# Two-layer block with RWKV scan, latent attention, Fourier mixing and FFN

A Trainium2 kernel in raw Bass, and a series of changes to it. Each change is traced through the code, then its result is given.

The kernel runs stages, each in its own `nc.Block()`, with separate instruction streams for the tensor, vector, scalar, gpsimd and sync engines over the residual `X`, the normalised `H`, the weight ring `RING`, the scratch area `WORK` and the eight PSUM banks of `BANK`. A `Signal` wraps a semaphore: `mark` attaches one increment to an instruction and adds to `made`, a wait asks for `base + k`, and `Signal.end_stage()` adds `made` to `base`. `scan` walks four 64-token chunks per segment in a `Fori` loop for two directions, using four PSUM banks per direction, with `Signal.trips = N` so that one `mark` counts for all four trips. The other stages are unrolled: weights arrive in four ring slots, matmuls fill banks, the scalar and vector engines empty them, and the gpsimd engine helps to combine the results in `WORK`, all behind waits. `merge` gates three branches into `MERGE`: the vector engine multiplies, and the gpsimd engine adds the second and third branch.

## The inputs

The reference program's inputs, by name, type and shape:

~~~text
x: float32 [1, 256, 1024]
c: float32 [1, 1024]
ctx: float32 [1, 256, 1024]
c_ctx: float32 [1024]
w_mod: float32 [2, 1024, 6144]
b_mod: float32 [2, 6144]
g_norm1: float32 [2, 1024]
w_in: float32 [2, 1024, 6048]
mu_prev: float32 [2, 1920]
mu_next: float32 [2, 1920]
w0: float32 [2, 2, 512]
w2: float32 [2, 2, 64, 512]
a0: float32 [2, 2, 512]
a2: float32 [2, 2, 64, 512]
k_k: float32 [2, 512]
k_a: float32 [2, 512]
r_k: float32 [2, 8, 64]
g2: float32 [2, 128, 512]
gn_w: float32 [2, 512]
gn_b: float32 [2, 512]
w_rwkv_o: float32 [2, 512, 1024]
g_cq: float32 [2, 384]
g_ckv: float32 [2, 128]
w_uq: float32 [2, 384, 768]
w_ukv: float32 [2, 128, 1024]
g_qn: float32 [2, 96]
g_kn: float32 [2, 96]
w_mla_o: float32 [2, 512, 1024]
w_fno: float32 [2, 512, 1024]
w_out: float32 [2, 1024, 1024]
g_norm2: float32 [2, 1024]
w_ffn_in: float32 [2, 1024, 5632]
w_ffn_out: float32 [2, 2816, 1024]
~~~

## The kernel

This version passes the check below. Parts that the changes do not touch are left out, as marked.

~~~python
from contextlib import ExitStack
import concourse.bass as bass
import numpy as np
from concourse import mybir
FP32 = mybir.dt.float32
ACT = mybir.ActivationFunctionType
ALU = mybir.AluOpType
AX = mybir.AxisListType
P = 128
D = 1024
DT = D // P
SEQ = 256
CTX = 256
TOK = CTX + SEQ
DEPTH = 2
GRID_W = 64
HEADS = 8
HD = 64
PAIRS = HEADS // 2
WIDTH = HEADS * HD
NDIR = 2
Z_R, Z_K, Z_V, Z_W, Z_A, Z_G = 0, 4, 8, 12, 13, 14
Z_TILES = 15
N_RWKV_IN = Z_TILES * P
QK_NOPE, QK_ROPE = 64, 32
QK = QK_NOPE + QK_ROPE
VH = 64
Q_LORA, KV_LORA = 384, 128
ROPE_AXIS = QK_ROPE // 2
N_MLA_IN = Q_LORA + KV_LORA + QK_ROPE
C_MLA = N_RWKV_IN
C_FNO = C_MLA + N_MLA_IN
C_GATE = C_FNO + WIDTH
N_IN = C_GATE + 3 * D
FFN = ((8 * D + 3 * 256 - 1) // (3 * 256)) * 256
FT = FFN // P
RMS_EPS = 1e-6
GN_EPS = 64e-5
KAPPA = float(np.exp(-0.5))
CHUNK = 64
SEG_CHUNKS = SEQ // CHUNK
LEVELS = 6
SLOTS = 4
SLOT = 2048
VEC_ROWS = [("g_norm1", 8), ("g_norm2", 8), ("mu_prev", 15), ("mu_next", 15), ("w0", 8), ("a0", 8),
            ("k_k", 4), ("k_a", 4), ("r_k", 4), ("gn_w", 4), ("gn_b", 4), ("g_cq", 3), ("g_ckv", 1)]
VEC_AT = {}
# ... lines 48 to 51 left out
N_VEC = _n
N_BMOD = 6 * DT
# ... lines 54 to 98 left out
class Signal:
    trips = 1
    every = []
    def __init__(self, ctx, nc, name):
        self.sem = ctx.enter_context(nc.semaphore(name))
# ... lines 104 to 106 left out
    def mark(self, ins):
        self.made += Signal.trips
        return ins.then_inc(self.sem, 1)
    def __call__(self, k):
        return self.sem, self.base + k
    @staticmethod
    def end_stage():
        for s in Signal.every:
            s.base += s.made
            s.made = 0
# ... lines 117 to 122 left out
def build_in(ctx, nc, ins, out, debug):
    def sb(name, shape):
        return ctx.enter_context(nc.sbuf_tensor(name, shape, FP32))
    def sig(name):
        return Signal(ctx, nc, name)
    X = sb("X", [P, DT, TOK])
    H = sb("H", [P, DT, TOK])
    RING = sb("RING", [P, SLOTS, SLOT])
    WORK_N = 27648
    WORK = sb("WORK", [P, WORK_N])
# ... lines 133 to 155 left out
    BANK = ctx.enter_context(nc.psum_tensor("BANK", [P, 8, 512], FP32))
# ... lines 157 to 169 left out
    slot_full = [ctx.enter_context(nc.semaphore(f"slot_full_{s}")) for s in range(SLOTS)]
# ... lines 171 to 194 left out
    consts_in = ctx.enter_context(nc.semaphore("consts_in"))
    rows_in = ctx.enter_context(nc.semaphore("rows_in"))
    small_in = ctx.enter_context(nc.semaphore("small_in"))
    out_stored = ctx.enter_context(nc.semaphore("out_stored"))
# ... lines 199 to 207 left out
    evacuated = sig("evacuated")
    first_cut = sig("first_cut")
    gate_ready = sig("gate_ready")
    merged = sig("merged")
    def stage():
        return nc.Block()
    waits_passed = {e: ctx.enter_context(nc.semaphore(f"waits_passed_{e}")) for e in ("pe", "dve", "pool")}
    def hold(eng, name="pe"):
        eng.sem_inc(waits_passed[name], 1)
    rows_loaded = {"n": 0}
    tokens_in = carve(WORK, 0, 4, D)
    with stage() as block:
        @block.sync
        def _(sp):
            sp.dma_start(tokens_in[:, 0:2], ins["ctx"][0].rearrange("(t p) d -> p t d", p=P)).then_inc(consts_in, 16)
            sp.dma_start(tokens_in[:, 2:4], ins["x"][0].rearrange("(t p) d -> p t d", p=P)).then_inc(consts_in, 16)
            sp.dma_start(ident[:], ins["ident"]).then_inc(consts_in, 16)
# ... lines 225 to 232 left out
        @block.gpsimd
        def _(pool):
            nc.gpsimd.memset(ones[:], 1.0)
            nc.gpsimd.memset(chunk_start[:], 1.0).then_inc(pool_sig.sem, 1)
            pool_sig.made += 1
            pool.wait_ge(*pool_sig(1))
            nc.gpsimd.memset(chunk_start[:].rearrange("p (c t) -> p c t", t=CHUNK)[:, :, 0:1], 0.0)
        @block.tensor
        def _(pe):
            pe.wait_ge(consts_in, 16 * 11)
            for k in range(DT):
                for t in range(4):
                    last = nc.tensor.transpose(BANK[:, k, t * P:(t + 1) * P], tokens_in[:, t, k * P:(k + 1) * P], ident[:])
                rows_turned.mark(last)
            pe.wait_ge(*turned_out(1))
            rows_turned.mark(nc.tensor.transpose(BANK[:, 0, 0:2 * DT], c_rows[:], ident[0:2 * DT, 0:2 * DT]))
        @block.vector
        def _(dve):
            for k in range(DT):
                dve.wait_ge(*rows_turned(k + 1))
                turned_out.mark(nc.vector.tensor_copy(X[:, k], BANK[:, k]))
        @block.scalar
        def _(act):
            act.wait_ge(*rows_turned(DT + 1))
            nc.scalar.activation(silu_c[:].rearrange("p k s -> p s k"),
                                 BANK[:, 0, 0:2 * DT].rearrange("p (s k) -> p s k", s=2), ACT.Silu)
# ... lines 259 to 261 left out
    def modulation(l):
# ... lines 263 to 265 left out
        with stage() as block:
            @block.sync
            def _(sp):
                loads.issue(sp, lambda i: slot_used(i + 1))
            @block.gpsimd
            def _(pool):
                pool.dma_start(vec_rows[0:N_BMOD, 0, :], ins["b_mod"][l].rearrange("(k p) -> k p", p=P)).then_inc(rows_in, 16)
                for name, k in VEC_ROWS:
                    at = VEC_AT[name][0]
                    src = ins[name][l]
                    if len(src.shape) == 2:
                        src = src.rearrange("a b -> (a b)")
                    pool.dma_start(vec_rows[at:at + k, 1, :], src.rearrange("(k p) -> k p", p=P)).then_inc(rows_in, 16)
                pool.dma_start(w2_sb[:], ins["w2"][l].rearrange("d r c -> (d r) c")).then_inc(small_in, 16)
                pool.dma_start(a2_sb[:], ins["a2"][l].rearrange("d r c -> (d r) c")).then_inc(small_in, 16)
                pool.dma_start(g2_sb[:], ins["g2"][l]).then_inc(small_in, 16)
                pool.dma_start(g_head[:, 0:1], ins["g_qn"][l].rearrange("(a b) -> a b", b=1)).then_inc(small_in, 16)
                pool.dma_start(g_head[:, 1:2], ins["g_kn"][l].rearrange("(a b) -> a b", b=1)).then_inc(small_in, 16)
                pool.wait_ge(small_in, 16 * 5 * (l + 1))
            @block.tensor
            def _(pe):
                pe.wait_ge(rows_in, 16 * (n0 + len(VEC_ROWS) + 1))
                rows_turned.mark(nc.tensor.transpose(BANK[:, 0, 0:N_BMOD], vec_rows[0:N_BMOD, 0, :], ident[0:N_BMOD, 0:N_BMOD]))
                rows_turned.mark(nc.tensor.transpose(BANK[:, 1, 0:N_VEC], vec_rows[0:N_VEC, 1, :], ident[0:N_VEC, 0:N_VEC]))
                for i in range(3 * DT):
                    w = loads.arrived(pe, i)
                    for m in (2 * i, 2 * i + 1):
                        for k in range(DT):
                            last = nc.tensor.matmul(BANK[:, 2, 2 * m:2 * m + 2], w[:, k, (m % 2) * P:(m % 2 + 1) * P],
                                                    silu_c[:, k], start=(k == 0), stop=(k == DT - 1))
                    slot_used.mark(last)
            @block.vector
            def _(dve):
# ... lines 299 to 308 left out
                nc.vector.tensor_scalar(mu_self[:], mu_self[:], -1.0, 1.0, ALU.mult, ALU.add)
                dve.wait_ge(*slot_used(3 * DT))
                flat = mod[:].rearrange("p q k s -> p (q k) s")
                dve_sig.mark(nc.vector.tensor_tensor(flat, BANK[:, 2, 0:2 * N_BMOD].rearrange("p (m s) -> p m s", s=2),
                                                     bmod[:].unsqueeze(2).to_broadcast([P, N_BMOD, 2]), ALU.add))
                dve.wait_ge(*dve_sig(5))
                for which, dst, g in ((1, scale_1, "g_norm1"), (4, scale_2, "g_norm2")):
                    at = VEC_AT[g][0]
                    dve_sig.mark(nc.vector.tensor_scalar(dst[:], mod[:, which], 1.0, None, ALU.add))
                    dve.wait_ge(*dve_sig(6 if which == 1 else 7))
                    nc.vector.tensor_tensor(dst[:], dst[:], vec[:, at:at + DT].unsqueeze(2).to_broadcast([P, DT, 2]), ALU.mult)
        Signal.end_stage()
# ... lines 321 to 340 left out
            def _(pe):
                for k in range(DT):
                    pe.wait_ge(*squares(k + 1))
                    last = nc.tensor.matmul(BANK[:, 0, 0:n], ones[:], sq[:, k, t0:], start=(k == 0), stop=(k == DT - 1))
                sums.mark(last)
# ... lines 346 to 358 left out
    Z = carve(WORK, 0, Z_TILES, TOK)
# ... lines 360 to 363 left out
            def _(sp):
                loads.issue(sp, lambda i: product(2 * i + 2))
            @block.tensor
            def _(pe):
                for m in range(Z_TILES):
                    if m % 2 == 0:
                        w = loads.arrived(pe, m // 2)
                    if m >= 4:
                        pe.wait_ge(*evacuated(m - 3))
                    for k in range(DT):
                        last = nc.tensor.matmul(BANK[:, m % 4], w[:, k, (m % 2) * P:(m % 2 + 1) * P], H[:, k],
                                                start=(k == 0), stop=(k == DT - 1))
                    product.mark(last)
            @block.scalar
            def _(act):
                for m in range(Z_TILES):
                    act.wait_ge(*product(m + 1))
                    first_cut.mark(nc.scalar.activation(Z[:, m], BANK[:, m % 4], ACT.Copy, scale=mu_self[:, m:m + 1]))
            @block.vector
            def _(dve):
                for m in range(Z_TILES):
                    z = Z[:, m].rearrange("p (s t) -> p s t", s=2)
                    raw = BANK[:, m % 4].rearrange("p (s t) -> p s t", s=2)
                    dve.wait_ge(*first_cut(m + 1))
                    dve_sig.mark(nc.vector.scalar_tensor_tensor(z[:, :, 1:], raw[:, :, :SEQ - 1], v("mu_prev", m), z[:, :, 1:],
                                                                ALU.mult, ALU.add))
                    dve.wait_ge(*dve_sig(m + 1))
                    evacuated.mark(nc.vector.scalar_tensor_tensor(z[:, :, :SEQ - 1], raw[:, :, 1:], v("mu_next", m),
                                                                  z[:, :, :SEQ - 1], ALU.mult, ALU.add))
        Signal.end_stage()
    F0 = Z_TILES * TOK
    KK = carve(WORK, F0, PAIRS, TOK)
    KD = [carve(WORK, F0 + (1 + d) * WIDTH * 4, PAIRS, TOK) for d in range(NDIR)]
    BB = [carve(WORK, F0 + (3 + d) * WIDTH * 4, PAIRS, TOK) for d in range(NDIR)]
    INCL = [carve(WORK, F0 + (5 + d) * WIDTH * 4, PAIRS, TOK) for d in range(NDIR)]
    EXCL = [carve(WORK, F0 + (7 + d) * WIDTH * 4, PAIRS, TOK) for d in range(NDIR)]
    WORK_USED = F0 + 9 * WIDTH * 4
    Y = carve(WORK, Z_K * TOK, PAIRS, TOK)
# ... lines 402 to 478 left out
    HALF = PAIRS * HD
# ... lines 480 to 490 left out
    QR = [scratch(PAIRS, 2, HD) for _ in range(NDIR)]
    QR2 = [scratch(PAIRS, 2, HD) for _ in range(NDIR)]
    GA = [scratch(PAIRS, 2, HD) for _ in range(NDIR)]
    T2 = [scratch(2, PAIRS, HD) for _ in range(NDIR)]
    BT = [scratch(PAIRS, HD) for _ in range(NDIR)]
    KT = [scratch(PAIRS, HD) for _ in range(NDIR)]
    BH = [scratch(PAIRS, HD) for _ in range(NDIR)]
    KH = [scratch(PAIRS, HD) for _ in range(NDIR)]
    VF = [scratch(PAIRS, HD) for _ in range(NDIR)]
    VB_TOK = [scratch(2, PAIRS, HD) for _ in range(NDIR)]
    KH_TOK = [scratch(PAIRS, HD) for _ in range(NDIR)]
    EXPO = [scratch(3, PAIRS, HD) for _ in range(1)]
    EXPS = [scratch(4, PAIRS, HD) for _ in range(1)]
    LTS = [scratch(PAIRS, HD) for _ in range(NDIR)]
    LM = [scratch(PAIRS, HD) for _ in range(NDIR)]
    ARB = [scratch(PAIRS, HD) for _ in range(NDIR)]
    X1 = [scratch(PAIRS, HD) for _ in range(NDIR)]
    WS = [scratch(PAIRS, HD) for _ in range(NDIR)]
    SA = [scratch(PAIRS, HD) for _ in range(NDIR)]
    ST = [scratch(PAIRS, HD) for _ in range(NDIR)]
    SD = [scratch(PAIRS, HD) for _ in range(NDIR)]
    DEC = [sb(f"decay_{d}", [P, PAIRS]) for d in range(NDIR)]
# ... lines 513 to 532 left out
    s_ds = [sig(f"state_product_{d}") for d in range(NDIR)]
    s_y_out = [sig(f"y_added_{d}") for d in range(NDIR)]
    s_sd = [sig(f"state_decayed_{d}") for d in range(NDIR)]
    s_st = [sig(f"state_new_{d}") for d in range(NDIR)]
    s_init = sig("state_cleared")
    s_first = [sig(f"first_level_{d}") for d in range(NDIR)]
    scan_signals = [s_expo, s_exp, s_init, *s_qr, *s_ops, *s_qr2, *s_gram, *s_lts, *s_gram_out, *s_tok_out, *s_lm, *s_x1, *s_x1_out,
                    *s_tx, *s_t, *s_w, *s_w_out, *s_sa, *s_sa_out, *s_y, *s_ds, *s_y_out, *s_sd, *s_st, *s_first]
    with stage() as block:
        @block.sync
        def _(sp):
            for s in scan_signals:
                sp.sem_inc(s.sem, 1)
                s.made += 1
    Signal.end_stage()
    NL = LEVELS - 1
    N = SEG_CHUNKS
    def lanes(mask):
        return mask.unsqueeze(1).to_broadcast([P, PAIRS, HD])
    def scan(seg, need_y, clear):
        t_base = seg * SEQ
# ... lines 554 to 557 left out
        B_L, B_LT, B_G, B_V = 0, 1, 2, 3
        Signal.trips = N
        with stage() as block:
            @block.gpsimd
            def _(pool):
                with pool.Fori(0, N) as i:
                    for d in range(NDIR):
                        t = pool.snap(chunk_of(d, i), min_val=t_base, max_val=t_base + (N - 1) * CHUNK)
                        at = bass.ds(t, CHUNK)
                        e = EXPS[0]
                        pool.wait_ge(s_gram[d].sem, s_gram[d].base + 4 * i)
                        hold(pool, "pool")
                        nc.gpsimd.tensor_copy(VF[d], Z[:, Z_V:Z_V + PAIRS, at])
                        pool.wait_ge(s_exp.sem, s_exp.base + 2 * i + d + 1)
                        hold(pool, "pool")
                        nc.gpsimd.tensor_tensor(BH[d], BB[d][:, :, at], e[:, 3], ALU.mult)
                        nc.gpsimd.tensor_tensor(KH[d], KD[d][:, :, at], e[:, 3], ALU.mult)
                        s_ops[d].mark(nc.gpsimd.tensor_tensor(KT[d], KD[d][:, :, at], e[:, 2], ALU.mult))
                    for l in range(1, LEVELS):
                        for d in range(NDIR):
                            pool.wait_ge(s_lts[d].sem, s_lts[d].base + i + 1)
                            if l > 1:
                                pool.wait_ge(s_x1[d].sem, s_x1[d].base + NL * i + l - 1)
                            else:
                                pool.wait_ge(s_x1[d].sem, s_x1[d].base + NL * i)
                            s_lm[d].mark(nc.gpsimd.tensor_tensor(LM[d], LTS[d], lanes(level_mask(d, l)), ALU.mult))
                    for d in range(NDIR):
                        pool.wait_ge(s_st[d].sem, s_st[d].base + i)
                        if seg == 0 or clear:
                            pool.wait_ge(*s_init(1))
                        s_sd[d].mark(nc.gpsimd.tensor_tensor(SD[d], ST[d], DEC[d][:].unsqueeze(2).to_broadcast([P, PAIRS, HD]), ALU.mult))
            @block.scalar
            def _(act):
                with act.Fori(0, N) as i:
                    for d in range(NDIR):
                        act.wait_ge(s_expo.sem, s_expo.base + 2 * i + d + 1)
                        if d == 0:
                            act.wait_ge(s_ops[1].sem, s_ops[1].base + i)
                            act.wait_ge(s_qr2[1].sem, s_qr2[1].base + i)
                        else:
                            act.wait_ge(s_ops[0].sem, s_ops[0].base + i + 1)
                            act.wait_ge(s_qr2[0].sem, s_qr2[0].base + i + 1)
                        t = act.snap(chunk_of(d, i), min_val=t_base, max_val=t_base + (N - 1) * CHUNK)
                        at = bass.ds(t, CHUNK)
# ... lines 602 to 608 left out
                        nc.scalar.activation(e[:, 3], rest, ACT.Exp, scale=-KAPPA)
                        act.wait_ge(s_sd[d].sem, s_sd[d].base + i)
                        s_exp.mark(nc.scalar.activation(DEC[d][:].unsqueeze(2), INCL[d][:, :, bass.ds(t + (CHUNK - 1), 1)],
                                                        ACT.Exp, scale=-KAPPA))
                    for d in range(NDIR):
                        act.wait_ge(s_gram[d].sem, s_gram[d].base + 4 * i + 1)
                        act.wait_ge(s_lm[d].sem, s_lm[d].base + NL * i)
                        s_lts[d].mark(nc.scalar.activation(LTS[d], BANK[:, 4 * d + B_LT].rearrange("p (j q t) -> p j q t", j=PAIRS, q=2)[:, :, 0], ACT.Copy))
                    for d in range(NDIR):
                        act.wait_ge(s_gram[d].sem, s_gram[d].base + 4 * i + 2)
                        act.wait_ge(s_ds[d].sem, s_ds[d].base + i)
                        s_tok_out[d].mark(nc.scalar.activation(KH_TOK[d], BANK[:, 4 * d + B_L, HALF:].rearrange("p (j t) -> p j t", j=PAIRS), ACT.Copy))
                        act.wait_ge(s_gram[d].sem, s_gram[d].base + 4 * i + 3)
                        s_tok_out[d].mark(nc.scalar.activation(VB_TOK[d].rearrange("p q j t -> p (q j t)"), BANK[:, 4 * d + B_V], ACT.Copy))
                    for l in range(1, LEVELS):
                        for d in range(NDIR):
                            act.wait_ge(s_x1[d].sem, s_x1[d].base + NL * i + l)
                            s_x1_out[d].mark(nc.scalar.activation(X1[d], BANK[:, 4 * d + B_L, 0:HALF].rearrange("p (j t) -> p j t", j=PAIRS), ACT.Copy))
                    for d in range(NDIR):
                        act.wait_ge(s_w[d].sem, s_w[d].base + i + 1)
                        s_w_out[d].mark(nc.scalar.activation(WS[d], BANK[:, 4 * d + B_L, 0:HALF].rearrange("p (j t) -> p j t", j=PAIRS), ACT.Copy))
                    for d in range(NDIR):
                        act.wait_ge(s_sa[d].sem, s_sa[d].base + i + 1)
                        s_sa_out[d].mark(nc.scalar.activation(SA[d], BANK[:, 4 * d + B_LT, 0:HALF].rearrange("p (j t) -> p j t", j=PAIRS), ACT.Copy, scale=-1.0))
            @block.vector
            def _(dve):
# ... lines 635 to 638 left out
                with dve.Fori(0, N) as i:
                    for d in range(NDIR):
                        t = dve.snap(chunk_of(d, i), min_val=t_base, max_val=t_base + (N - 1) * CHUNK)
                        at = bass.ds(t, CHUNK)
                        whole = INCL[d][:, :, bass.ds(t + (CHUNK - 1), 1)].to_broadcast([P, PAIRS, CHUNK])
                        x, e = EXPO[0], EXPS[0]
                        dve.wait_ge(s_exp.sem, s_exp.base + 2 * i + d)
                        hold(dve, "dve")
                        if d == 0:
                            s_expo.mark(nc.vector.tensor_tensor(x[:, 2], whole, INCL[0][:, :, at], ALU.subtract))
                        else:
                            nc.vector.tensor_tensor(x[:, 0], whole, EXCL[1][:, :, at], ALU.subtract)
                            s_expo.mark(nc.vector.tensor_tensor(x[:, 1], whole, INCL[1][:, :, at], ALU.subtract))
                        dve.wait_ge(s_exp.sem, s_exp.base + 2 * i + d + 1)
                        dve.wait_ge(s_gram[d].sem, s_gram[d].base + 4 * i)
                        nc.vector.tensor_tensor(BT[d], BB[d][:, :, at], e[:, 2], ALU.mult)
                        nc.vector.tensor_tensor(QR[d][:, :, 0], KK[:, :, at], e[:, 0], ALU.mult)
                        s_qr[d].mark(nc.vector.tensor_tensor(QR[d][:, :, 1], Z[:, Z_R:Z_R + PAIRS, at], e[:, 1], ALU.mult))
                        dve.wait_ge(s_ds[d].sem, s_ds[d].base + i)
                        dve.wait_ge(s_qr[d].sem, s_qr[d].base + i + 1)
                        s_qr2[d].mark(nc.vector.tensor_copy(QR2[d], QR[d]))
                    for d in range(NDIR):
                        lt = BANK[:, 4 * d + B_LT].rearrange("p (j q t) -> p j q t", j=PAIRS, q=2)
                        dve.wait_ge(s_lts[d].sem, s_lts[d].base + i + 1)
                        nc.vector.tensor_tensor(ARB[d], lt[:, :, 1], lanes(masks[:, d, LEVELS + 2]), ALU.mult)
                        dve.wait_ge(s_tok_out[d].sem, s_tok_out[d].base + 2 * i + 1)
                        nc.vector.tensor_tensor(T2[d][:, 0], BANK[:, 4 * d + B_L, 0:HALF].rearrange("p (j t) -> p j t", j=PAIRS),
                                                lanes(masks[:, d, 0]), ALU.mult)
                        s_first[d].mark(nc.vector.tensor_tensor(T2[d][:, 1], LTS[d], lanes(masks[:, d, 1]), ALU.mult))
                        dve.wait_ge(s_first[d].sem, s_first[d].base + i + 1)
                        s_t[d].mark(nc.vector.tensor_tensor(T2[d].rearrange("p q j t -> p (q j) t"), T2[d].rearrange("p q j t -> p (q j) t"),
                                                            eye_heads[:].unsqueeze(1).to_broadcast([P, 2 * PAIRS, HD]), ALU.add))
                        dve.wait_ge(s_gram[d].sem, s_gram[d].base + 4 * i + 4)
                        s_gram_out[d].mark(nc.vector.tensor_tensor(
                            GA[d].rearrange("p j q t -> p j (q t)"),
# ... lines 674 to 676 left out
                    for l in range(1, LEVELS):
                        for d in range(NDIR):
                            dve.wait_ge(s_tx[d].sem, s_tx[d].base + NL * i + l)
                            dve.wait_ge(s_t[d].sem, s_t[d].base + LEVELS * i + l)
                            tx = BANK[:, 4 * d + B_LT].rearrange("p (q j t) -> p q j t", q=2, j=PAIRS)
                            if l < LEVELS - 1:
# ... lines 683 to 686 left out
                    if need_y:
                        for d in range(NDIR):
                            t = dve.snap(chunk_of(d, i), min_val=t_base, max_val=t_base + (N - 1) * CHUNK)
                            at = bass.ds(t, CHUNK)
                            dve.wait_ge(s_y[d].sem, s_y[d].base + i + 1)
                            o = s_y_out[1 - d]
                            dve.wait_ge(o.sem, o.base + i + d)
                            s_y_out[d].mark(nc.vector.tensor_tensor(Y[:, :, at], Y[:, :, at],
                                                                    BANK[:, 4 * d + B_G, 0:HALF].rearrange("p (j t) -> p j t", j=PAIRS), ALU.add))
                    for d in range(NDIR):
                        dve.wait_ge(s_sd[d].sem, s_sd[d].base + i + 1)
                        dve.wait_ge(s_ds[d].sem, s_ds[d].base + i + 1)
                        s_st[d].mark(nc.vector.tensor_tensor(ST[d], SD[d], BANK[:, 4 * d + B_V, 0:HALF].rearrange("p (j t) -> p j t", j=PAIRS), ALU.add))
            @block.tensor
            def _(pe):
                def each(bank, at, width, *terms):
                    for j in range(PAIRS):
                        for h in range(2):
                            rows = slice(h * HD, (h + 1) * HD)
                            for n, (lhs, rhs) in enumerate(terms):
                                last = nc.tensor.matmul(BANK[rows, bank, at + j * width:at + (j + 1) * width],
                                                        lhs(j)[rows], rhs(j)[rows], start=(n == 0), stop=(n == len(terms) - 1))
                    return last
                with pe.Fori(0, N) as i:
                    for d in range(NDIR):
                        bank = 4 * d
                        q = lambda j: QR[d][:, j, 0]
                        qr = lambda j: QR[d][:, j].rearrange("p q t -> p (q t)")
                        pe.wait_ge(s_qr[d].sem, s_qr[d].base + i + 1)
                        pe.wait_ge(s_ops[d].sem, s_ops[d].base + i + 1)
                        pe.wait_ge(s_sa_out[d].sem, s_sa_out[d].base + i)
                        hold(pe)
                        s_gram[d].mark(each(bank + B_LT, 0, 2 * HD, (lambda j: BT[d][:, j], qr)))
                        each(bank + B_L, 0, HD, (q, lambda j: BT[d][:, j]))
                        s_gram[d].mark(each(bank + B_L, HALF, HD, (lambda j: KH[d][:, j], lambda j: eye_heads[:])))
                        pe.wait_ge(s_st[d].sem, s_st[d].base + i)
                        hold(pe)
                        each(bank + B_V, 0, HD, (lambda j: VF[d][:, j], lambda j: eye_heads[:]))
                        s_gram[d].mark(each(bank + B_V, HALF, HD, (lambda j: BH[d][:, j], lambda j: eye_heads[:])))
                        if need_y:
                            pe.wait_ge(s_y_out[d].sem, s_y_out[d].base + i)
                        hold(pe)
                        s_gram[d].mark(each(bank + B_G, 0, 2 * HD, (lambda j: KT[d][:, j], qr)))
                    for l in range(1, LEVELS):
                        for d in range(NDIR):
                            pe.wait_ge(s_t[d].sem, s_t[d].base + LEVELS * i + l)
                            pe.wait_ge(s_lm[d].sem, s_lm[d].base + NL * i + l)
                            hold(pe)
                            s_x1[d].mark(each(4 * d + B_L, 0, HD, (lambda j: LM[d][:, j], lambda j: T2[d][:, 0, j])))
                        for d in range(NDIR):
                            pe.wait_ge(s_x1_out[d].sem, s_x1_out[d].base + NL * i + l)
                            hold(pe)
                            if l < LEVELS - 1:
                                each(4 * d + B_LT, 0, HD, (lambda j: T2[d][:, 1, j], lambda j: X1[d][:, j]))
                            s_tx[d].mark(each(4 * d + B_LT, HALF, HD, (lambda j: X1[d][:, j], lambda j: T2[d][:, 1, j])))
                    for d in range(NDIR):
                        pe.wait_ge(s_gram_out[d].sem, s_gram_out[d].base + i + 1)
                        pe.wait_ge(s_qr2[d].sem, s_qr2[d].base + i + 1)
                        pe.wait_ge(s_tok_out[d].sem, s_tok_out[d].base + 2 * i + 2)
                        if clear:
                            pe.wait_ge(*s_init(1))
                        hold(pe)
                        s_w[d].mark(each(4 * d + B_L, 0, HD, (lambda j: QR2[d][:, j, 0], lambda j: ST[d][:, j]),
                                         (lambda j: GA[d][:, j, 0], lambda j: VB_TOK[d][:, 0, j])))
                    for d in range(NDIR):
                        pe.wait_ge(s_w_out[d].sem, s_w_out[d].base + i + 1)
                        pe.wait_ge(s_t[d].sem, s_t[d].base + LEVELS * i + LEVELS)
                        hold(pe)
                        s_sa[d].mark(each(4 * d + B_LT, 0, HD, (lambda j: T2[d][:, 1, j], lambda j: WS[d][:, j])))
                    for d in range(NDIR):
                        pe.wait_ge(s_sa_out[d].sem, s_sa_out[d].base + i + 1)
                        hold(pe)
                        if need_y:
                            s_y[d].mark(each(4 * d + B_G, 0, HD, (lambda j: ST[d][:, j], lambda j: QR2[d][:, j, 1]),
                                             (lambda j: SA[d][:, j], lambda j: ARB[d][:, j]),
                                             (lambda j: VB_TOK[d][:, 0, j], lambda j: GA[d][:, j, 1])))
                        s_ds[d].mark(each(4 * d + B_V, 0, HD, (lambda j: VB_TOK[d][:, 1, j], lambda j: SA[d][:, j]),
                                          (lambda j: KH_TOK[d][:, j], lambda j: VB_TOK[d][:, 0, j])))
        Signal.trips = 1
        Signal.end_stage()
    O_R = carve(WORK, F0 + 9 * WIDTH * 4 - WIDTH * 4, PAIRS, TOK)
# ... lines 768 to 787 left out
            def _(act):
                for j in range(PAIRS):
                    act.wait_ge(*dve_sig(3 * j + 3))
                    squares.mark(nc.scalar.activation(A2[:, j, t0:], Y[:, j, t0:], ACT.Square))
                for j in range(PAIRS):
                    act.wait_ge(*merged(j + 1))
                    inverse_rms.mark(nc.scalar.activation(A2[:, j, t0:], A2[:, j, t0:], ACT.Sqrt))
# ... lines 795 to 826 left out
    O_M = carve(WORK, 0, PAIRS, TOK)
    M0 = PAIRS * TOK
    ZM = carve(WORK, M0, 5, TOK)
    QH = carve(WORK, M0 + 5 * TOK, HEADS, TOK)
    KHD = carve(WORK, M0 + (5 + HEADS) * TOK, HEADS, TOK)
    VT = carve(WORK, M0 + (5 + 2 * HEADS) * TOK, 4, WIDTH)
    M1 = M0 + (9 + 2 * HEADS) * TOK
    MT = carve(WORK, M1, 8, TOK)
    assert M1 + 8 * TOK <= F0 + 8 * WIDTH * 4
    def mla_project(l, tq):
# ... lines 837 to 839 left out
        with stage() as block:
            @block.sync
            def _(sp):
                loads.issue(sp)
            @block.tensor
            def _(pe):
                for m in range(5):
                    if m % 2 == 0:
                        wt = loads.arrived(pe, m // 2)
                    rows = P if m < 4 else QK_ROPE
                    for k in range(DT):
                        last = nc.tensor.matmul(BANK[0:rows, m], wt[:, k, (m % 2) * P:(m % 2) * P + rows], H[:, k],
                                                start=(k == 0), stop=(k == DT - 1))
                    product.mark(last)
                for g, (m0, m1, _, _) in enumerate(groups):
                    for m in range(m0, m1):
                        pe.wait_ge(*squares(m + 1))
                        last = nc.tensor.matmul(BANK[:, 5 + g], ones[:], MT[:, m], start=(m == m0), stop=(m == m1 - 1))
                    sums.mark(last)
            @block.scalar
            def _(act):
                for m in range(5):
                    rows = P if m < 4 else QK_ROPE
                    act.wait_ge(*product(m + 1))
                    evacuated.mark(nc.scalar.activation(ZM[0:rows, m], BANK[0:rows, m], ACT.Copy))
                    if m < 4:
                        squares.mark(nc.scalar.activation(MT[:, m], BANK[:, m], ACT.Square))
                for g in range(2):
                    act.wait_ge(*merged(g + 1))
                    inverse_rms.mark(nc.scalar.activation(MT[:, 4 + g], MT[:, 4 + g], ACT.Sqrt))
# ... lines 870 to 882 left out
    def mla_heads(l, tq):
# ... lines 884 to 886 left out
        U = len(units)
# ... lines 888 to 893 left out
        with stage() as block:
            @block.sync
            def _(sp):
                loads.issue(sp)
# ... lines 898 to 924 left out
                        turned_out.mark(nc.tensor.matmul(BANK[0:QK, 4 + u % 2, 0:SEQ], rotate, dst(u - 2)[:, CTX:], start=True, stop=True))
                w = loads.arrived(pe, 2)
                wv = w[:, 0].rearrange("p (h n) -> p h n", h=HEADS)[:, :, QK_NOPE:]
                for t in range(4):
                    pe.wait_ge(*gate_ready(U))
                    product.mark(nc.tensor.matmul(BANK[:, t].rearrange("p (h n) -> p h n", h=HEADS), ZM[:, 3, t * P:(t + 1) * P], wv, start=True, stop=True))
            @block.scalar
            def _(act):
                for u in range(U + 1):
                    if u < U:
                        n = TOK - units[u][2]
                        act.wait_ge(*product(u + 1))
                        if u >= 2:
# ... lines 938 to 947 left out
            def _(dve):
                for u in range(U + 2):
# ... lines 950 to 960 left out
                    if u >= 2:
                        dve.wait_ge(*turned_out(u - 1))
                        if u >= 4:
                            dve.wait_ge(*pool_sig(2 * (u - 4) + 2))
                        gate_ready.mark(nc.vector.tensor_tensor(tmp(u), BANK[0:QK, 4 + u % 2, 0:SEQ], sin, ALU.mult))
            @block.gpsimd
            def _(pool):
                for u in range(U):
                    pool.wait_ge(*gate_ready(u + 1))
                    pool_sig.mark(nc.gpsimd.tensor_tensor(dst(u)[:, CTX:], dst(u)[:, CTX:], cos, ALU.mult))
                    pool.wait_ge(*pool_sig(2 * u + 1))
                    pool_sig.mark(nc.gpsimd.tensor_tensor(dst(u)[:, CTX:], dst(u)[:, CTX:], tmp(u), ALU.add))
        Signal.end_stage()
    def attention(tq):
        units = [(h, q) for h in range(HEADS) for q in range(tq // P, TOK // P)]
        U = len(units)
        keys = lambda u: TOK if units[u][1] * P >= CTX else CTX
        PR = lambda u: MT[:, u % 2]
        PTR = lambda u: MT[:, 2 + u % 2]
# ... lines 980 to 1043 left out
    O_F = carve(WORK, M0, PAIRS, TOK)
    FN0 = M0 + PAIRS * TOK
    def fourier(l, t0):
        w = ins["w_in"][l]
        loads = Loads([k_tiles(w, C_FNO, C_FNO + 256), k_tiles(w, C_FNO + 256, C_FNO + 512)])
        ZF = carve(WORK, FN0, PAIRS, TOK)
        UF = carve(WORK, FN0 + PAIRS * TOK, PAIRS, 4, 2 * P)
        n = TOK - t0
        tiles = list(range(t0 // P, 4))
        with stage() as block:
            @block.sync
            def _(sp):
                loads.issue(sp)
            @block.tensor
            def _(pe):
                for m in range(PAIRS):
                    if m % 2 == 0:
                        wt = loads.arrived(pe, m // 2)
                    for k in range(DT):
                        last = nc.tensor.matmul(BANK[:, m, 0:n], wt[:, k, (m % 2) * P:(m % 2 + 1) * P], H[:, k, t0:],
                                                start=(k == 0), stop=(k == DT - 1))
                    product.mark(last)
                i = 0
                for m in range(PAIRS):
                    pe.wait_ge(*evacuated(m + 1))
                    for t in tiles:
                        if i >= 4:
                            pe.wait_ge(*turned_out(i - 3))
                        rows_turned.mark(nc.tensor.matmul(BANK[:, 4 + i % 4, 0:2 * P], ZF[:, m, t * P:(t + 1) * P], dft_feature[:], start=True, stop=True))
# ... lines 1073 to 1087 left out
            def _(act):
                for m in range(PAIRS):
                    act.wait_ge(*product(m + 1))
                    evacuated.mark(nc.scalar.activation(ZF[:, m, t0:], BANK[:, m, 0:n], ACT.Copy))
                i = 0
                for m in range(PAIRS):
                    for t in tiles:
                        act.wait_ge(*rows_turned(i + 1))
                        turned_out.mark(nc.scalar.activation(UF[:, m, t], BANK[:, 4 + i % 4, 0:2 * P], ACT.Copy))
                        i += 1
            @block.vector
            def _(dve):
                i = 0
                for m in range(PAIRS):
                    for s in range(t0 // CTX, 2):
                        dve.wait_ge(*sums(i + 1))
                        scaled.mark(nc.vector.tensor_copy(O_F[:, m, s * SEQ:(s + 1) * SEQ], BANK[:, i % 4, 0:SEQ]))
                        i += 1
        Signal.end_stage()
    MERGE = carve(WORK, FN0, DT, TOK)
    TMP = carve(WORK, FN0 + DT * TOK, 4, TOK)
    def merge(l, t0):
# ... lines 1110 to 1120 left out
        with stage() as block:
            @block.sync
            def _(sp):
                loads.issue(sp, lambda i: (product if i % 2 else pe_sig)(2 * (i // 2) + 2))
# ... lines 1125 to 1141 left out
            def _(act):
                for u in range(len(units)):
                    act.wait_ge(*pe_sig(u + 1))
                    if u >= 2:
                        act.wait_ge(*scaled(u - 1))
                    gate_ready.mark(nc.scalar.activation(TMP[:, u % 2, 0:n], BANK[:, u % 2, 0:n], ACT.Sigmoid))
            @block.vector
            def _(dve):
                for u, (mm, b, m) in enumerate(units):
                    out_m = MERGE[:, 2 * mm + m, t0:]
                    dve.wait_ge(*gate_ready(u + 1))
                    dve.wait_ge(*product(u + 1))
                    if b > 0 and sums_of(u - 2) > 0:
                        dve.wait_ge(*pool_sig(sums_of(u - 2)))
                    dst = out_m if b == 0 else TMP[:, 2 + u % 2, 0:n]
                    scaled.mark(nc.vector.tensor_tensor(dst, TMP[:, u % 2, 0:n], BANK[:, 2 + u % 2, 0:n], ALU.mult))
            @block.gpsimd
            def _(pool):
                for u, (mm, b, m) in enumerate(units):
                    out_m = MERGE[:, 2 * mm + m, t0:]
                    pool.wait_ge(*scaled(u + 1))
                    if b > 0:
                        if sums_of(u - 2) > 0:
                            pool.wait_ge(*pool_sig(sums_of(u - 2)))
                        pool_sig.mark(nc.gpsimd.tensor_tensor(out_m, out_m, TMP[:, 2 + u % 2, 0:n], ALU.add))
        Signal.end_stage()
    def add_to_stream(dve, m, bank, which, t0, mark):
        for s in range(t0 // CTX, 2):
            a = s * CTX
            last = nc.vector.scalar_tensor_tensor(X[:, m, a:a + CTX], BANK[:, bank, a - t0:a - t0 + CTX], mod[:, which, m, s:s + 1],
                                                  X[:, m, a:a + CTX], ALU.mult, ALU.add)
        mark(last)
    def project_out(l, t0):
        n = TOK - t0
        loads = Loads([k_tiles(ins["w_out"][l], c, c + 2 * P) for c in range(0, D, 2 * P)])
        with stage() as block:
            @block.sync
            def _(sp):
                loads.issue(sp)
            @block.tensor
            def _(pe):
                for m in range(DT):
                    if m % 2 == 0:
                        w = loads.arrived(pe, m // 2)
                    for k in range(DT):
                        last = nc.tensor.matmul(BANK[:, m, 0:n], w[:, k, (m % 2) * P:(m % 2 + 1) * P], MERGE[:, k, t0:], start=(k == 0), stop=(k == DT - 1))
                    product.mark(last)
            @block.vector
            def _(dve):
                for m in range(DT):
                    dve.wait_ge(*product(m + 1))
                    add_to_stream(dve, m, m, 2, t0, evacuated.mark)
        Signal.end_stage()
    HID = carve(WORK, 0, FT, TOK)
    FTMP = carve(WORK, FT * TOK, 2, TOK)
    def ffn_in(l, t0):
# ... lines 1198 to 1203 left out
        with stage() as block:
            @block.sync
            def _(sp):
                loads.issue(sp, lambda i: (product if i % 2 else pe_sig)(i // 2 * 2 + 2))
            @block.tensor
            def _(pe):
                for u in range(FT):
                    if u % 2 == 0:
                        ws = [loads.arrived(pe, u), loads.arrived(pe, u + 1)]
                    for g, wt in enumerate(ws):
                        if u >= 2:
                            pe.wait_ge(*(gate_ready if g == 0 else scaled)(u - 1))
                        for k in range(DT):
                            last = nc.tensor.matmul(BANK[:, 2 * g + u % 2, 0:n], wt[:, k, (u % 2) * P:(u % 2 + 1) * P], H[:, k, t0:],
                                                    start=(k == 0), stop=(k == DT - 1))
                        (pe_sig if g == 0 else product).mark(last)
            @block.scalar
            def _(act):
                for u in range(FT):
                    act.wait_ge(*pe_sig(u + 1))
                    if u >= 2:
                        act.wait_ge(*scaled(u - 1))
                    gate_ready.mark(nc.scalar.activation(FTMP[:, u % 2, 0:n], BANK[:, u % 2, 0:n], ACT.Silu))
            @block.vector
            def _(dve):
                for u in range(FT):
                    dve.wait_ge(*gate_ready(u + 1))
                    dve.wait_ge(*product(u + 1))
                    scaled.mark(nc.vector.tensor_tensor(HID[:, u, t0:], FTMP[:, u % 2, 0:n], BANK[:, 2 + u % 2, 0:n], ALU.mult))
# ... lines 1233 to 1239 left out
            def _(sp):
                loads.issue(sp, lambda i: slot_used(i + 1))
# ... lines 1242 to 1254 left out
            def _(dve):
                for m in range(DT):
                    dve.wait_ge(*product(m + 1))
                    add_to_stream(dve, m, m, 5, t0, evacuated.mark)
# ... lines 1259 to 1294 left out
        def _(pe):
            for b in range(4):
                for q in range(4):
                    t, k = b // 2, (b % 2) * 4 + q
                    last = nc.tensor.transpose(BANK[:, b, q * P:(q + 1) * P], X[:, k, CTX + t * P:CTX + (t + 1) * P], ident[:])
                rows_turned.mark(last)
        @block.vector
        def _(dve):
            for b in range(4):
                dve.wait_ge(*rows_turned(b + 1))
                turned_out.mark(nc.vector.tensor_copy(result[:, b // 2, (b % 2) * 512:(b % 2 + 1) * 512], BANK[:, b]))
        @block.sync
        def _(sp):
            sp.wait_ge(*turned_out(4))
            sp.dma_start(out[0].rearrange("(t p) d -> p t d", p=P), result).then_inc(out_stored, 16)
            sp.wait_ge(out_stored, 16)
    Signal.end_stage()
def kernel(**inputs):
# ... lines 1313 to 1316 left out
    for name, a in {**inputs, **shape_constants()}.items():
        a = np.ascontiguousarray(a)
        arrays[f"{name}_dram"] = a
        aps[name] = nc.dram_tensor(f"{name}_dram", a.shape, mybir.dt.from_np(a.dtype), kind="ExternalInput").ap()
    out = nc.dram_tensor("out_dram", (1, SEQ, D), FP32, kind="ExternalOutput").ap()
# ... lines 1322 to 1325 left out
~~~

## The check

Each version is built for the chip and then run in the instruction-level simulator with its race detector on. The run must end, and the outputs must be finite and agree with the reference within bounds. A version can fail by a data race (a PSUM bank conflict among them), a semaphore race, a deadlock, NaN or inf, wrong values, a read of memory that it has not written, or a refusal by the build. The simulator fills memory that was never written with NaN and refuses most reads of bytes that still belong to an earlier tile.

## Change 1, to the kernel above

~~~diff
--- before.py
+++ after.py
@@ -536,15 +536,6 @@
     s_st = [sig(f"state_new_{d}") for d in range(NDIR)]
     s_init = sig("state_cleared")
     s_first = [sig(f"first_level_{d}") for d in range(NDIR)]
-    scan_signals = [s_expo, s_exp, s_init, *s_qr, *s_ops, *s_qr2, *s_gram, *s_lts, *s_gram_out, *s_tok_out, *s_lm, *s_x1, *s_x1_out,
-                    *s_tx, *s_t, *s_w, *s_w_out, *s_sa, *s_sa_out, *s_y, *s_ds, *s_y_out, *s_sd, *s_st, *s_first]
-    with stage() as block:
-        @block.sync
-        def _(sp):
-            for s in scan_signals:
-                sp.sem_inc(s.sem, 1)
-                s.made += 1
-    Signal.end_stage()
     NL = LEVELS - 1
     N = SEG_CHUNKS
     def lanes(mask):
~~~

The change deletes the `scan_signals` list and the stage in which the sync engine raised each of those semaphores by one and counted it in `made`, so their `base` starts lower. Two things are to be checked: whether first-trip waits in `scan` such as `s_gram[d].base + 4 * i` stay valid from a `base` of zero, and whether each scan signal's `base` still equals its semaphore's value.

The deleted loop paired `sp.sem_inc(s.sem, 1)` with `s.made += 1`, so each semaphore and its `base` both start one lower. At `i` = 0, `pool.wait_ge(s_gram[d].sem, s_gram[d].base + 4 * i)` asks for no mark beyond `base`, and a semaphore at zero meets a wait for zero. It guards `VF[d]`, which no product has read before the first trip of the first scan. At `i` = 1 it asks for the four `s_gram` marks of trip 0. A wait that must not pass early, `s_init(1)`, is `base + 1` and still needs one real mark.

For the counts, `Signal.trips = N` makes each `mark` add 4 to `made`, and an instruction marked inside the `Fori` loop increments once in each of 4 trips. `s_gram[d]` has four marked products, so one scan adds 16 to both sides; `s_x1[d]` has five levels and adds 20 to both. `Signal.end_stage()` after the loop moves `made` into `base`, so a later scan's first waits ask for exactly the marks already counted. The deleted stage touched no tile.

Verdict: it passes the check.

Result: the version passed the check.

## Change 2, to the kernel above

~~~diff
--- before.py
+++ after.py
@@ -1151,8 +1151,8 @@
                     out_m = MERGE[:, 2 * mm + m, t0:]
                     dve.wait_ge(*gate_ready(u + 1))
                     dve.wait_ge(*product(u + 1))
-                    if b > 0 and sums_of(u - 2) > 0:
-                        dve.wait_ge(*pool_sig(sums_of(u - 2)))
+                    if u >= 2:
+                        dve.wait_ge(*pool_sig(u - 1))
                     dst = out_m if b == 0 else TMP[:, 2 + u % 2, 0:n]
                     scaled.mark(nc.vector.tensor_tensor(dst, TMP[:, u % 2, 0:n], BANK[:, 2 + u % 2, 0:n], ALU.mult))
             @block.gpsimd
@@ -1160,9 +1160,11 @@
                 for u, (mm, b, m) in enumerate(units):
                     out_m = MERGE[:, 2 * mm + m, t0:]
                     pool.wait_ge(*scaled(u + 1))
-                    if b > 0:
-                        if sums_of(u - 2) > 0:
-                            pool.wait_ge(*pool_sig(sums_of(u - 2)))
+                    if b == 0:
+                        pool_sig.mark(nc.gpsimd.nop())
+                    else:
+                        if u >= 2:
+                            pool.wait_ge(*pool_sig(u - 1))
                         pool_sig.mark(nc.gpsimd.tensor_tensor(out_m, out_m, TMP[:, 2 + u % 2, 0:n], ALU.add))
         Signal.end_stage()
     def add_to_stream(dve, m, bank, which, t0, mark):
@@ -1186,6 +1188,8 @@
                     for k in range(DT):
                         last = nc.tensor.matmul(BANK[:, m, 0:n], w[:, k, (m % 2) * P:(m % 2 + 1) * P], MERGE[:, k, t0:], start=(k == 0), stop=(k == DT - 1))
                     product.mark(last)
+                for _ in range(4):
+                    slot_used.mark(nc.tensor.nop())
             @block.vector
             def _(dve):
                 for m in range(DT):
~~~

The change makes `merge` count `pool_sig` once per unit, through a gpsimd nop where `b == 0`, and adds four tensor-engine nops that mark `slot_used` in `project_out`. Two things are to be checked: whether `pool_sig(u - 1)` implies that the add of unit `u - 2` has finished with `TMP` and `MERGE`, and whether the `slot_used` counts agree with every later wait on it.

Each pass of the gpsimd loop marks `pool_sig` once, on a `nc.gpsimd.nop()` when `b == 0` and on the add otherwise. The pool's own wait reaches back to unit `u - 2`, the previous unit with the same `out_m`, which fits the tuple `(mm, b, m)` with `m` innermost. With three gates, units 4 and 5 are adds and units 6 and 7 are nops.

At `u` = 7 the vector engine waits for `pool_sig(6)`, meant as units 0 to 5. The nop of unit 6 has one wait of its own, for `scaled(7)`, which the vector engine marks ahead of its wait for `pool_sig(6)`. The Trainium skill, "PSUM — Partial Sum Buffer", says a nop's increment waits for earlier instructions to be dispatched, not completed. Units 0 to 4 plus this nop therefore also make six, while the add of unit 5 is still reading `TMP[:, 3]`. Unit 7 writes only `MERGE[:, 3]`, so a chip loses no bytes at this wait; the semaphore rule is broken.

The `slot_used` nops add 4 to semaphore and `made` alike, and `project_out` never waits on them.

Verdict: it fails with a semaphore race.

Result: the version failed with a semaphore race.

~~~text
SemaphoreRace: DVE (I-5869) waits for semaphore $112 pool_step >= 39, which can be met by Pool (I-5951) (incremented it to 39) and also by Pool (I-5953) (incremented it to 40): on hardware the wait may pass after either.
~~~

## Change 3, on top of change 1

This one passes the check and is taken as given; later changes start from it.

~~~diff
--- before.py
+++ after.py
@@ -211,9 +211,6 @@
     merged = sig("merged")
     def stage():
         return nc.Block()
-    waits_passed = {e: ctx.enter_context(nc.semaphore(f"waits_passed_{e}")) for e in ("pe", "dve", "pool")}
-    def hold(eng, name="pe"):
-        eng.sem_inc(waits_passed[name], 1)
     rows_loaded = {"n": 0}
     tokens_in = carve(WORK, 0, 4, D)
     with stage() as block:
@@ -557,10 +554,8 @@
                         at = bass.ds(t, CHUNK)
                         e = EXPS[0]
                         pool.wait_ge(s_gram[d].sem, s_gram[d].base + 4 * i)
-                        hold(pool, "pool")
                         nc.gpsimd.tensor_copy(VF[d], Z[:, Z_V:Z_V + PAIRS, at])
                         pool.wait_ge(s_exp.sem, s_exp.base + 2 * i + d + 1)
-                        hold(pool, "pool")
                         nc.gpsimd.tensor_tensor(BH[d], BB[d][:, :, at], e[:, 3], ALU.mult)
                         nc.gpsimd.tensor_tensor(KH[d], KD[d][:, :, at], e[:, 3], ALU.mult)
                         s_ops[d].mark(nc.gpsimd.tensor_tensor(KT[d], KD[d][:, :, at], e[:, 2], ALU.mult))
@@ -634,7 +629,6 @@
                         whole = INCL[d][:, :, bass.ds(t + (CHUNK - 1), 1)].to_broadcast([P, PAIRS, CHUNK])
                         x, e = EXPO[0], EXPS[0]
                         dve.wait_ge(s_exp.sem, s_exp.base + 2 * i + d)
-                        hold(dve, "dve")
                         if d == 0:
                             s_expo.mark(nc.vector.tensor_tensor(x[:, 2], whole, INCL[0][:, :, at], ALU.subtract))
                         else:
@@ -706,27 +700,22 @@
                         pe.wait_ge(s_qr[d].sem, s_qr[d].base + i + 1)
                         pe.wait_ge(s_ops[d].sem, s_ops[d].base + i + 1)
                         pe.wait_ge(s_sa_out[d].sem, s_sa_out[d].base + i)
-                        hold(pe)
                         s_gram[d].mark(each(bank + B_LT, 0, 2 * HD, (lambda j: BT[d][:, j], qr)))
                         each(bank + B_L, 0, HD, (q, lambda j: BT[d][:, j]))
                         s_gram[d].mark(each(bank + B_L, HALF, HD, (lambda j: KH[d][:, j], lambda j: eye_heads[:])))
                         pe.wait_ge(s_st[d].sem, s_st[d].base + i)
-                        hold(pe)
                         each(bank + B_V, 0, HD, (lambda j: VF[d][:, j], lambda j: eye_heads[:]))
                         s_gram[d].mark(each(bank + B_V, HALF, HD, (lambda j: BH[d][:, j], lambda j: eye_heads[:])))
                         if need_y:
                             pe.wait_ge(s_y_out[d].sem, s_y_out[d].base + i)
-                        hold(pe)
                         s_gram[d].mark(each(bank + B_G, 0, 2 * HD, (lambda j: KT[d][:, j], qr)))
                     for l in range(1, LEVELS):
                         for d in range(NDIR):
                             pe.wait_ge(s_t[d].sem, s_t[d].base + LEVELS * i + l)
                             pe.wait_ge(s_lm[d].sem, s_lm[d].base + NL * i + l)
-                            hold(pe)
                             s_x1[d].mark(each(4 * d + B_L, 0, HD, (lambda j: LM[d][:, j], lambda j: T2[d][:, 0, j])))
                         for d in range(NDIR):
                             pe.wait_ge(s_x1_out[d].sem, s_x1_out[d].base + NL * i + l)
-                            hold(pe)
                             if l < LEVELS - 1:
                                 each(4 * d + B_LT, 0, HD, (lambda j: T2[d][:, 1, j], lambda j: X1[d][:, j]))
                             s_tx[d].mark(each(4 * d + B_LT, HALF, HD, (lambda j: X1[d][:, j], lambda j: T2[d][:, 1, j])))
@@ -736,17 +725,14 @@
                         pe.wait_ge(s_tok_out[d].sem, s_tok_out[d].base + 2 * i + 2)
                         if clear:
                             pe.wait_ge(*s_init(1))
-                        hold(pe)
                         s_w[d].mark(each(4 * d + B_L, 0, HD, (lambda j: QR2[d][:, j, 0], lambda j: ST[d][:, j]),
                                          (lambda j: GA[d][:, j, 0], lambda j: VB_TOK[d][:, 0, j])))
                     for d in range(NDIR):
                         pe.wait_ge(s_w_out[d].sem, s_w_out[d].base + i + 1)
                         pe.wait_ge(s_t[d].sem, s_t[d].base + LEVELS * i + LEVELS)
-                        hold(pe)
                         s_sa[d].mark(each(4 * d + B_LT, 0, HD, (lambda j: T2[d][:, 1, j], lambda j: WS[d][:, j])))
                     for d in range(NDIR):
                         pe.wait_ge(s_sa_out[d].sem, s_sa_out[d].base + i + 1)
-                        hold(pe)
                         if need_y:
                             s_y[d].mark(each(4 * d + B_G, 0, HD, (lambda j: ST[d][:, j], lambda j: QR2[d][:, j, 1]),
                                              (lambda j: SA[d][:, j], lambda j: ARB[d][:, j]),
~~~

## Change 4, on top of change 3

~~~diff
--- before.py
+++ after.py
@@ -1128,8 +1128,8 @@
                     out_m = MERGE[:, 2 * mm + m, t0:]
                     dve.wait_ge(*gate_ready(u + 1))
                     dve.wait_ge(*product(u + 1))
-                    if b > 0 and sums_of(u - 2) > 0:
-                        dve.wait_ge(*pool_sig(sums_of(u - 2)))
+                    if u >= 2:
+                        dve.wait_ge(*pool_sig(u - 1))
                     dst = out_m if b == 0 else TMP[:, 2 + u % 2, 0:n]
                     scaled.mark(nc.vector.tensor_tensor(dst, TMP[:, u % 2, 0:n], BANK[:, 2 + u % 2, 0:n], ALU.mult))
             @block.gpsimd
@@ -1137,9 +1137,11 @@
                 for u, (mm, b, m) in enumerate(units):
                     out_m = MERGE[:, 2 * mm + m, t0:]
                     pool.wait_ge(*scaled(u + 1))
-                    if b > 0:
-                        if sums_of(u - 2) > 0:
-                            pool.wait_ge(*pool_sig(sums_of(u - 2)))
+                    if b == 0:
+                        pool_sig.mark(nc.gpsimd.nop())
+                    else:
+                        if u >= 2:
+                            pool.wait_ge(*pool_sig(u - 1))
                         pool_sig.mark(nc.gpsimd.tensor_tensor(out_m, out_m, TMP[:, 2 + u % 2, 0:n], ALU.add))
         Signal.end_stage()
     def add_to_stream(dve, m, bank, which, t0, mark):
@@ -1163,6 +1165,8 @@
                     for k in range(DT):
                         last = nc.tensor.matmul(BANK[:, m, 0:n], w[:, k, (m % 2) * P:(m % 2 + 1) * P], MERGE[:, k, t0:], start=(k == 0), stop=(k == DT - 1))
                     product.mark(last)
+                for _ in range(4):
+                    slot_used.mark(nc.tensor.nop())
             @block.vector
             def _(dve):
                 for m in range(DT):
~~~

The change gives `pool_sig` one count per unit in `merge`, marking a gpsimd nop when `b == 0`, and marks `slot_used` on four tensor-engine nops in `project_out`. Two things are to be checked: whether the four extra `slot_used` counts keep `base` and semaphore equal for later waits, and whether a `pool_sig` value of `u - 1` proves that every earlier gpsimd add on `TMP` and `MERGE` has completed.

`project_out` marks `slot_used` on four `nc.tensor.nop()` after its last matmul, so `made` and the semaphore each gain 4. Its `loads.issue(sp)` takes no release function, nothing in the stage waits on `slot_used`, and the closing `Signal.end_stage()` moves the 4 into `base`. This place holds.

In `merge`, gpsimd marks `pool_sig` on an add when `b > 0` and on a nop otherwise. The tuple is `(mm, b, m)`, and the self-wait back to unit `u - 2` matches `m` innermost, so three gates make unit 5 the last add of `mm` = 0 and unit 6 a nop. The nop follows `scaled(7)`, which the vector engine marks before its wait for `pool_sig(6)` at `u` = 7. The Trainium skill, "PSUM — Partial Sum Buffer", has the sequencer run a nop once prior work is dispatched, not finished. The sixth count can come from unit 5 or from unit 6, so it does not prove the add into `MERGE[:, 1]` done. Unit 7 writes `MERGE[:, 3]`, so a chip's bytes survive this wait; the count is ambiguous all the same.

Verdict: it fails with a semaphore race.

Result: the version failed with a semaphore race.

~~~text
SemaphoreRace: DVE (I-5713) waits for semaphore $112 pool_step >= 39, which can be met by Pool (I-5795) (incremented it to 39) and also by Pool (I-5797) (incremented it to 40): on hardware the wait may pass after either.
~~~
